# A change to a kernel

A Trainium2 kernel in raw Bass. Each change is traced through the code before it is run; then its result is given, and at the end why.

## The inputs

From the reference program:

~~~python
D_MODEL = 2048
BATCH = 1
SEQ = 256
DEPTH = 1
BRANCH_W = D_MODEL // 2
N_BRANCHES = 3
CONV_A_WIDTH = 31
ATT_PATTERNS = ((128, 1), (512, 4), (2048, 16))
ATT_GROUPS = len(ATT_PATTERNS)
ATT_HEADS = 8
ATT_HEAD_DIM = BRANCH_W // ATT_HEADS
ATT_W = ATT_GROUPS * ATT_HEADS * ATT_HEAD_DIM
ATT_BLOCK = 128
CONV_C_WIDTH = 3
OFF_Q = 2 * BRANCH_W
OFF_K = OFF_Q + ATT_W
OFF_V = OFF_K + ATT_W
OFF_C = OFF_V + ATT_W
OFF_G = OFF_C + 3 * BRANCH_W
N_IN = OFF_G + N_BRANCHES * D_MODEL
MOE_EXPERTS = 64
MOE_TOPK = 8
MOE_GROUPS = 8
MOE_TOPK_GROUPS = 4
MOE_FFN = D_MODEL // 8
MOE_SHARED_FFN = MOE_FFN
MOE_ROUTED_SCALE = 2.5
MOE_BLOCK = 128
LN_EPS = 1e-5
NEG_INF = -1e30
kernel_name = "hybrid_gated_conformer_dilated_shortconv_moe"
_drawn_inputs = setup_inputs
def setup_inputs(seed: int = 0) -> dict:
    key = jax.random.key(seed)
    ks = jax.random.split(key, 21)
    L, D, F = DEPTH, D_MODEL, MOE_FFN
    beta = (8.0 * DEPTH) ** -0.25
    def nrm(k, shape, scale):
        return jax.random.normal(k, shape, jnp.float32) * scale
    return {
        "x": nrm(ks[0], (BATCH, SEQ, D), 1.0),
        "w_in": nrm(ks[1], (L, D, N_IN), D ** -0.5),
        "conv_a_w": nrm(ks[2], (L, CONV_A_WIDTH, BRANCH_W), CONV_A_WIDTH ** -0.5),
        "conv_a_b": nrm(ks[3], (L, BRANCH_W), 0.01),
        "ln_a_g": 1.0 + nrm(ks[4], (L, BRANCH_W), 0.01),
        "ln_a_b": nrm(ks[5], (L, BRANCH_W), 0.01),
        "conv_c_w": nrm(ks[6], (L, CONV_C_WIDTH, BRANCH_W), CONV_C_WIDTH ** -0.5),
        "w_branch": nrm(ks[7], (L, N_BRANCHES, BRANCH_W, D), BRANCH_W ** -0.5),
        "w_out": nrm(ks[8], (L, D, D), D ** -0.5 * beta),
        "ln1_g": 1.0 + nrm(ks[9], (L, D), 0.01),
        "ln1_b": nrm(ks[10], (L, D), 0.01),
        "router_w": nrm(ks[11], (L, D, MOE_EXPERTS), D ** -0.5),
        "router_bias": nrm(ks[12], (L, MOE_EXPERTS), 0.01),
        "w_gate": nrm(ks[13], (L, MOE_EXPERTS, D, F), D ** -0.5),
        "w_up": nrm(ks[14], (L, MOE_EXPERTS, D, F), D ** -0.5),
        "w_down": nrm(ks[15], (L, MOE_EXPERTS, F, D), F ** -0.5 * beta),
        "ws_gate": nrm(ks[16], (L, D, MOE_SHARED_FFN), D ** -0.5),
        "ws_up": nrm(ks[17], (L, D, MOE_SHARED_FFN), D ** -0.5),
        "ws_down": nrm(ks[18], (L, MOE_SHARED_FFN, D), MOE_SHARED_FFN ** -0.5 * beta),
        "ln2_g": 1.0 + nrm(ks[19], (L, D), 0.01),
        "ln2_b": nrm(ks[20], (L, D), 0.01),
    }
def setup_inputs(seed=0):
    import zlib
    import numpy as np
    out = dict(_drawn_inputs(seed))
    spreads = {}
    factors = {'conv_a_b': 3.419, 'ln_a_g': 4.488, 'ln_a_b': 10.77, 'ln2_g': 33.893, 'ln2_b': 33.377}
    for name, (base, spread) in spreads.items():
        noise = np.random.default_rng([zlib.crc32(name.encode()), seed]).standard_normal(out[name].shape)
        drawn = base * np.exp(spread * noise) if base else spread * noise
        out[name] = __import__('jax').numpy.asarray(drawn.astype(out[name].dtype))
    for name, factor in factors.items():
        out[name] = (out[name] * factor).astype(out[name].dtype)
    return out
~~~

## The kernel

This version passes the check below. Parts that the changes do not touch are left out, as marked.

~~~python
from contextlib import ExitStack
import concourse.bass as bass
from concourse import mybir
P = 128
F32 = mybir.dt.float32
F32R = mybir.dt.float32r
I32 = mybir.dt.int32
U32 = mybir.dt.uint32
ACT = mybir.ActivationFunctionType
ALU = mybir.AluOpType
AX_X = mybir.AxisListType.X
KB = 1024
# ... lines 13 to 25 left out
RING = 6
class Unit:
    def __init__(self, base, length, i, j, sums_before=0):
        self.n = base + length * i + j
        self.ring = j % 4
# ... lines 31 to 35 left out
        self.first = isinstance(i, int) and base + length * i + j < 4
        self.first_bank = isinstance(i, int) and base + length * i + j < 2
def build(nc, x, w_in, conv_a_w, conv_a_b, ln_a_g, ln_a_b, conv_c_w, w_branch, w_out, ln1_g, ln1_b,
# ... lines 39 to 53 left out
    E = w_gate.shape[1]
# ... lines 55 to 66 left out
    with ctx:
        base0 = -(-nc.sbuf_base // 32) * 32
        def at(name, shape, dt, kb):
            return nc.alloc_sbuf_tensor_at(name, shape, dt, offset=base0 + int(kb * KB))
        def sem(name):
            return ctx.enter_context(nc.semaphore(name))
# ... lines 73 to 109 left out
        mean_var = tiny[:, 8:12].rearrange("p (a b) -> p a b", a=2)
        var_eps = tiny[:, 12:14]
        std = tiny[:, 14:16]
        rstd = tiny[:, 16:18]
        w_sum = tiny[:, 18:20]
        w_rcp = tiny[:, 20:22]
        tok_no = tiny[:, 22:24]
        chunk_sum = tiny[:, 24:32].rearrange("p (a c) -> p a c", a=2)
        squares = tiny[:, 32:34]
        minus_mean = tiny[:, 34:36]
        row_total = tiny[:, 36:38]
        eps = tiny[:, 38:39]
        merged_hi = at("merged_hi", [P, KT, TOK], F32R, 96)
        merged_lo = at("merged_lo", [P, KT, TOK], F32R, 112)
        acc = at("acc", [P, TT, D], F32, 144)
        ln_g = at("ln_g", [P, D], F32, 128)
        ln_b = at("ln_b", [P, D], F32, 136)
        ring = [at(f"ring{r}", [P, 2, 2048], F32, 16 * r) for r in range(RING)]
        h_hi = at("h_hi", [P, TT, D], F32R, 96)
        h_lo = at("h_lo", [P, TT, D], F32R, 112)
        h_turn = at("h_turn", [P, TT, D], F32, 176)
        y_hi = [at(f"y_hi{r}", [P, D], F32R, 128 + 8 * r) for r in range(2)]
# ... lines 132 to 138 stand in the diff
        ln2_gt = at("ln2_gt", [P, D], F32, 136)
        ln2_bt = at("ln2_bt", [P, D], F32, 184)
        centred = at("centred", [P, TT, D], F32, 160)
        square = at("square", [P, D], F32, 112)
        choice = at("choice", [P, TT, E], F32, 192)
        scores = at("scores", [P, TT, E], F32, 192.5)
        chosen = at("chosen", [P, TT, E], F32, 193)
        slot_of = at("slot_of", [P, TT, E], F32, 193.5)
        weight = at("weight", [P, TT, E], F32, 194)
        iota_slot = at("iota_slot", [P, TOK + SLOTS], F32, 194.5)
        bias_b = at("bias_b", [P, E], F32, 195.75)
        extra = at("extra", [P, E], F32, 195.75)
        job_ends = at("job_ends", [P, E], F32, 196)
        over_row = at("over_row", [P, E], F32, 196.25)
        count_of = at("count_of", [P, E], F32, 196.5)
        job_n = at("job_n", [P, 2, MAX_JOBS], F32, 196.75)
        job_expert = at("job_expert", [P, MAX_JOBS], I32, 197)
        job_first = at("job_first", [P, MAX_JOBS], I32, 197.125)
        quad_w = at("quad_w", [P, TT, 2, 4], F32R, 197.25)
        slot_w = at("slot_w", [P, 2], F32, 197.3125)
        top_in_group = at("top_in_group", [P, TT, N_ROUTE_GROUPS, 8], F32, 197.5)
        groups = at("groups", [P, TT, 16], F32, 198)
# ... lines 161 to 173 left out
        before = at("before", [P, P], F32, 205.75)
# ... lines 175 to 207 left out
        sh_down_v = ws_down.rearrange("e (t p) c -> e p t c", p=P)
        s_x = [sem(f"s_x{tt}") for tt in range(TT)]
        s_par, s_const, s_residue, s_turned, s_xhi, s_xlo = map(sem, (
            "s_par", "s_const", "s_residue", "s_turned", "s_xhi", "s_xlo"))
        s_raw = [sem(f"s_raw{r}") for r in range(2)]
        s_raw_first, s_hi_first, s_lo_first = map(sem, ("s_raw_first", "s_hi_first", "s_lo_first"))
        s_hi, s_lo, s_mm = map(sem, ("s_hi", "s_lo", "s_mm"))
        s_ev = [sem(f"s_ev{r}") for r in range(2)]
        s_scored, s_masked, s_exp, s_norm, s_pturn, s_pt, s_av, s_att = map(sem, (
            "s_scored", "s_masked", "s_exp", "s_norm", "s_pturn", "s_pt", "s_av", "s_att"))
        s_asig, s_glu, s_conv, s_asum, s_acent, s_asq, s_avar, s_astd, s_anorm, s_aout, s_apart = map(sem, (
            "s_asig", "s_glu", "s_conv", "s_asum", "s_acent", "s_asq", "s_avar", "s_astd", "s_anorm", "s_aout", "s_apart"))
        s_main, s_vout, s_summed, s_gsig, s_chsum, s_cbsum, s_rows, s_osum = map(sem, (
            "s_main", "s_vout", "s_summed", "s_gsig", "s_chsum", "s_cbsum", "s_rows", "s_osum"))
        s_ctap, s_gated, s_added, s_brhi, s_brlo, s_mturn, s_mhi, s_mlo = map(sem, (
            "s_ctap", "s_gated", "s_added", "s_brhi", "s_brlo", "s_mturn", "s_mhi", "s_mlo"))
        s_xr, s_lnp, s_var, s_std, s_scaled = map(sem, (
            "s_xr", "s_lnp", "s_var", "s_std", "s_scaled"))
        s_hturn, s_tokact, s_tokdve, s_hhi, s_hlo, s_rw, s_logit, s_score, s_chosen, s_count, s_counted, s_tab, s_bias = map(
            sem, ("s_hturn", "s_tokact", "s_tokdve", "s_hhi", "s_hlo", "s_rw", "s_logit", "s_score", "s_chosen", "s_count",
                  "s_counted", "s_tab", "s_bias"))
        s_tokturn, s_shgu, s_shsig, s_shhid, s_shturn, s_shht, s_shd, s_shacc = map(sem, (
# ... lines 230 to 236 stand in the diff
            "s_spread", "s_spreadt", "s_yhi", "s_ylo", "s_comb", "s_acc"))
        s_ln2p, s_done, s_turned_par, s_par_t, s_jobs, s_jobsel = map(sem, (
            "s_ln2p", "s_done", "s_turned_par", "s_par_t", "s_jobs", "s_jobsel"))
        s_stats, s_eps, s_rowchunk, s_yhic, s_yloc, s_mean, s_square, s_root, s_again, s_jobdone = map(sem, (
            "s_stats", "s_eps", "s_rowchunk", "s_yhic", "s_yloc", "s_mean", "s_square", "s_root", "s_again", "s_jobdone"))
        s_out = [sem(f"s_out{tt}") for tt in range(TT)]
        s_shifted = [sem(f"s_shifted{tt}") for tt in range(TT)]
        s_pool, s_dve = map(sem, ("s_pool", "s_dve"))
        BY_TOKEN = ("v0", "v1", "gb", "out")
        def seg(name, n, length, base, sums_before):
            return {"name": name, "n": n, "len": length, "base": base, "sums": sums_before,
                    "unroll": name in BY_TOKEN + ("aval", "cc")}
        segs, units, sums_units = [], 0, 0
        for name, n, length in (("qk0", 6, 4), ("v0", 3, 4), ("aval", CT // 4, 4), ("agate", CT // 4, 4),
                                ("qk1", 6, 4), ("v1", 3, 4), ("cc", CT // 4, 4), ("ch", CT // 4, 4),
                                ("cb", CT // 4, 4), ("gb", 3, 24), ("out", KT // 4, 4)):
            segs.append(seg(name, n, length, units, sums_units))
            units += n * length
            if name not in BY_TOKEN:
                sums_units += n * length
        at_seg = {s["name"]: s for s in segs}
        BASE_OUT = at_seg["out"]["base"]
# ... lines 259 to 263 left out
        def chunk(name, i, c):
            if name in ("v0", "v1"):
                col = OFF_Q + 2 * ATT_W + i * C + int(name[-1]) * (C // 2)
                return w_in_v[:, bass.ds(c * CT, CT), bass.ds(col, 512)]
            if name == "gb":
                if c % 3 == 2:
                    return w_branch_v[:, bass.ds(i * CT, CT), bass.ds(c // 3 * 512, 512)]
                return w_in_v[:, bass.ds(c % 3 * CT, CT), bass.ds(OFF_G + i * D + c // 3 * 512, 512)]
            if name == "out":
                return w_out_v[:, bass.ds(c * CT, CT), bass.ds(i * 512, 512)]
            if name in ("qk0", "qk1"):
                col = OFF_Q + i * C + int(name[-1]) * (C // 2) + c * 256
            elif name == "aval":
                col = i * 512 + c * 256
            elif name == "agate":
# ... lines 279 to 281 left out
            return w_in_v[:, :, bass.ds(col, 256)]
# ... lines 283 to 286 left out
        def tiles(ring, u, tok):
            if tok:
                return ring[:, u.ring, :].rearrange("p (t c) -> p t c", c=512)
            return ring[:, u.ring, :].rearrange("p (t c) -> p t c", t=KT)
        def is_first_unit(u):
            return isinstance(u.n, int) and u.n == 0
        def in_first_pair(u):
            return isinstance(u.n, int) and u.n < 2
# ... lines 295 to 300 left out
        def stream(eng, per_unit, evacuate, after, evicts_first=()):
            prev = None
            for s in segs:
                def body(i, s=s, prev=prev):
                    for j in range(s["len"]):
                        u = unit_of(s, i, j)
                        late = isinstance(i, int) and i == 0 and (s["name"], j) in evicts_first
# ... lines 308 to 311 left out
                        elif not (isinstance(i, int) and i == 0):
                            jj = s["len"] + j - 3
                            evacuate(s["name"], i - 1, jj, unit_of(s, i - 1, jj))
                        elif prev is not None:
                            jj = prev["len"] + j - 3
                            evacuate(prev["name"], prev["n"] - 1, jj, unit_of(prev, prev["n"] - 1, jj))
                        if late:
                            per_unit(s["name"], i, j, u)
                        after(s["name"], i, j)
                body(0)
                if s["unroll"]:
                    for i in range(1, s["n"]):
                        body(i)
                else:
                    with eng.Fori(1, s["n"]) as i:
                        body(i)
                prev = s
        LAST_OUT = KT // 4 - 1
        PAIRS = E // 2
        QUAD_SHARED = 5
        def unit_number(p, j, extra):
            return 6 * p + j + extra
        def unit_slot(j, extra):
# ... lines 335 to 342 stand in the diff
                body(q, 0)
            shared_down()
            with eng.Fori(QUAD_SHARED, QUADS - 1) as q:
                body(q, 1)
            body(QUADS - 1, 1)
        def is_first(q):
            return isinstance(q, int) and q == 0
        def is_last(q):
            return isinstance(q, int) and q == QUADS - 1
        def job_count(eng):
            eng.wait_ge(s_jobs, 1)
            return eng.value_load(jobs[0:1, 0:1], min_val=0, max_val=MAX_JOBS)
        def evacuated(eng, name):
            for r in range(2):
                eng.wait_ge(s_ev[r], at_seg[name]["sums"] // 2)
        def for_more_jobs(eng, n_jobs, job, then=None):
            with eng.If(n_jobs > 2):
                with eng.Fori(1, MAX_JOBS // 2) as i:
                    with eng.If(n_jobs > 2 * i):
                        job(i)
                if then is not None:
                    then()
        def job_tokens(i):
# ... lines 366 to 375 left out
        def _(sp):
            for tt in range(TT):
                sp.dma_start(x_rows[:, tt, :], x2[tt * P:(tt + 1) * P, :]).then_inc(s_x[tt], 16)
            def load_parameters():
                row = 0
                for v, k in ((conv_a_w[0, 0:16], 16), (conv_a_w[0, 16:TAPS_A], TAPS_A - 16), (conv_a_b, 1), (ln_a_g, 1),
                             (ln_a_b, 1), (conv_c_w[0], TAPS_C)):
                    sp.dma_start(par_rows[row:row + k, :], v).then_inc(s_par, 16)
                    row += k
            for s in segs:
                def body(i, s=s):
                    for c in range(s["len"] // 2):
                        u = unit_of(s, i, 2 * c)
                        if is_first_unit(u):
                            whole = raw[u.raw][:, :].rearrange("p (t c) -> p t c", t=KT)
                            for h, landed in enumerate((s_raw_first, s_raw[u.raw])):
                                part = slice(h * (KT // 2), (h + 1) * (KT // 2))
                                sp.dma_start(whole[:, part, :], chunk(s["name"], i, c)[:, part, :]).then_inc(landed, 16)
                            continue
                        if not u.first:
                            sp.wait_ge(s_lo, u.n - 2)
                        if by_token(s["name"]):
                            dst = raw[u.raw][:, :].rearrange("p (t c) -> p t c", t=CT)
                        else:
                            dst = raw[u.raw][:, :].rearrange("p (t c) -> p t c", t=KT)
                        sp.dma_start(dst, chunk(s["name"], i, c)).then_inc(s_raw[u.raw], 16)
                body(0)
                if s["name"] == "qk0":
                    load_parameters()
                with sp.Fori(1, s["n"]) as i:
                    body(i)
            for n, v in enumerate((sh_gate_v, sh_up_v)):
                sp.wait_ge(s_lo, units - 2 + 2 * n)
                sp.dma_start(ring[n][:, :, :].rearrange("p a m -> p (a m)"),
                             v[0:1, :, :].rearrange("e p m -> (e p) m")).then_inc(s_w[n], 16)
            sp.wait_ge(s_mm, units)
            def pair_source(j, e):
                if j < 4:
                    return (gate_v, up_v)[j // 2][e, :, bass.ds(j % 2 * 2048, 2048)]
                return down_v[e, :, bass.ds(j - 4, 1), :].rearrange("e p t c -> e p (t c)")
            def load_quad(q, extra):
# ... lines 417 to 428 stand in the diff
                            f = n - RING + 1
                            if f == 0:
# ... lines 431 to 438 stand in the diff
            quads(sp, load_quad, load_shared_down)
            def load_job(i):
                e = [sp.value_load(job_expert[0:1, bass.ds(2 * i + a, 1)], min_val=0, max_val=E - 1) for a in range(2)]
                for j in range(6):
                    sp.wait_ge(s_unit, unit_number(PAIRS + i, j, 1) - RING + 1)
                    r = unit_slot(j, 1)
                    for a in range(2):
                        sp.dma_start(ring[r][:, a, :], pair_source(j, bass.ds(e[a], 1)).rearrange("e p m -> (e p) m")
                                     ).then_inc(s_jobw[r], 16)
            n_jobs = job_count(sp)
            load_job(0)
            for_more_jobs(sp, n_jobs, load_job)
            for tt in range(TT):
                for half in range(2):
                    cols = slice(half * (D // 2), (half + 1) * (D // 2))
                    sp.wait_ge(s_out[tt], half + 1)
                    sp.dma_start(out2[tt * P:(tt + 1) * P, cols], acc[:, tt, cols]).then_inc(s_done, 16)
            sp.wait_ge(s_done, 16 * 4)
        @block.gpsimd
        def _(pool):
            pool.memset(ident[:, :], 0.0).then_inc(s_pool, 1)
            pool.memset(ones[:, :], 1.0).then_inc(s_const, 1)
# ... lines 461 to 510 left out
        def _(act):
# ... lines 512 to 532 left out
            def evacuate(name, i, j, u):
                main = ps_proj[u.bank][:, 0:TOK]
                if name in ("qk0", "qk1"):
                    both = q_k[:, bass.ds(i, 1), j, :]
                    act.wait_ge(s_mm, u.n + 1)
                    nc.scalar.activation(both.rearrange("p a c -> p (a c)"), main, ACT.Copy).then_inc(s_main, 1)
                elif name in ("v0", "v1"):
# ... lines 540 to 545 left out
                elif name == "aval":
                    dst = a_pad[:, bass.ds(4 * i + j, 1), TAPS_A - 1:].rearrange("p a c -> p (a c)")
                    if j == 0 and isinstance(i, int):
# ... lines 549 to 551 left out
                elif name == "agate":
                    act.wait_ge(s_summed, 4 * i + j + 1)
                    nc.scalar.activation(a_sig[j % 2][:, :], a_sig[j % 2][:, :], ACT.Sigmoid).then_inc(s_asig, 1)
                elif name == "cc":
                    if j < 3 and isinstance(i, int) and i == 0:
                        act.wait_ge(s_conv, CT * (TAPS_A - 1) + j + 1)
                    elif j == 3 and isinstance(i, int) and i == 0:
                        act.wait_ge(s_conv, CT * TAPS_A)
                    dst = c_pad[:, bass.ds(4 * i + j, 1), TAPS_C - 1:].rearrange("p a c -> p (a c)")
                    act.wait_ge(s_mm, u.n + 1)
                    nc.scalar.activation(dst, main, ACT.Copy).then_inc(s_main, 1)
                elif name == "gb" and j % 6 == 3:
# ... lines 564 to 602 left out
            def after(name, i, j):
                first = isinstance(i, int) and i == 0
# ... lines 605 to 642 left out
                nc.scalar.activation(xt[:, t:t + 4, tt * P:(tt + 1) * P],
                                     tok_bank[n].rearrange("p (t c) -> p t c", t=4), ACT.Copy).then_inc(s_tokact, 1)
            def round_rows(tt):
                act.wait_ge(s_hturn, tt + 1)
                nc.scalar.activation(h_hi[:, tt, :], h_turn[:, tt, :], ACT.Copy).then_inc(s_hhi, 1)
            root(0)
            for n in range(3):
                take_tokens(n)
            root(1)
            take_tokens(3)
            turn_rows(0)
            round_rows(0)
            turn_rows(1)
            for n in (4, 6):
                take_tokens(n)
            act.wait_ge(s_logit, 1)
            nc.scalar.activation(scores[:, :, :], swing[0][:, 0:TT * E].rearrange("p (a e) -> p a e", a=TT),
                                 ACT.Sigmoid).then_inc(s_score, 1)
            round_rows(1)
            def take_gathered(q, first, banks):
                for t in range(first, first + 4):
                    act.wait_ge(s_gathered, 8 * q + t + 1)
# ... lines 665 to 672 stand in the diff
                act.wait_ge(s_hturned, p + 1)
                nc.scalar.activation(ht[:, :, :], swing[0][:, 0:F].rearrange("p (f c) -> p f c", f=FT),
                                     ACT.Copy).then_inc(s_ht, 1)
            def take_spread(n):
                act.wait_ge(s_spread, n + 1)
# ... lines 678 to 684 stand in the diff
            for tt in range(TT):
                act.wait_ge(s_unit if tt else s_shgu, tt + 1)
                nc.scalar.activation(sh_hidden[tt][:, :], ps_proj[tt][:, 0:F], ACT.Silu).then_inc(s_shsig, 1)
            take_gathered(0, 0, first_banks)
            act.wait_ge(s_shturn, 1)
            for f in range(FT):
                nc.scalar.activation(sh_ht[f][:, :], swing[0][:, f * TOK:(f + 1) * TOK], ACT.Copy).then_inc(s_shht, 1)
            take_gathered(0, 4, first_banks)
            for tt in range(TT):
                act.wait_ge(s_tokturn, 4 * (tt + 1))
                nc.scalar.activation(acc[:, tt, :], acc[:, tt, :], ACT.Copy, scale=ALPHA).then_inc(s_scaled, 1)
            def quad(q, extra):
                silu(2 * q, 0, extra)
                if is_first(q):
                    take_spread(q)
                take_hidden(2 * q)
                if not is_first(q):
                    take_spread(q)
                take_rows(2 * q, 0, extra)
                silu(2 * q + 1, 1, extra)
                take_gathered(q + 1, 0, quad_banks)
                take_hidden(2 * q + 1)
                take_gathered(q + 1, 4, quad_banks)
                take_rows(2 * q + 1, 1, extra)
# ... lines 709 to 716 left out
            for c in range(4):
                if c < 3:
                    act.wait_ge(s_rowchunk, c + 1)
                else:
                    act.wait_ge(s_unit, unit_number(PAIRS + 1, 0, 1))
                nc.scalar.activation(y_hi[0][:, c * 512:(c + 1) * 512], y_bank[c], ACT.Copy).then_inc(s_yhic, 1)
            def one_job(i):
# ... lines 724 to 730 left out
                act.wait_ge(s_unit, unit_number(PAIRS + i + 1, 0, 1))
# ... lines 732 to 744 left out
        def _(dve):
# ... lines 746 to 778 left out
            def evacuate(name, i, j, u):
# ... lines 780 to 788 left out
                if name in ("qk0", "qk1"):
                    both = q_k[:, bass.ds(i, 1), j, :].rearrange("p a c -> p (a c)")
                    dve.wait_ge(s_main, mains(name, i, j))
                    nc.vector.tensor_tensor(both, rest, both, ALU.add).then_inc(s_ev[u.bank], 1)
                elif name == "aval":
                    dst = a_pad[:, bass.ds(4 * i + j, 1), TAPS_A - 1:].rearrange("p a c -> p (a c)")
                    dve.wait_ge(s_main, mains(name, i, j))
                    nc.vector.tensor_tensor(dst, rest, dst, ALU.add).then_inc(s_ev[u.bank], 1)
                elif name == "agate":
                    n = 4 * i + j
                    if not (isinstance(n, int) and n < 2):
# ... lines 800 to 803 left out
                elif name == "cc":
                    dst = c_pad[:, bass.ds(4 * i + j, 1), TAPS_C - 1:].rearrange("p a c -> p (a c)")
                    dve.wait_ge(s_main, mains(name, i, j))
                    nc.vector.tensor_tensor(dst, rest, dst, ALU.add).then_inc(s_ev[u.bank], 1)
                elif name == "ch":
                    n = 4 * i + j
                    if j == 0 and isinstance(i, int):
# ... lines 811 to 813 left out
                    y = branch[:, 2, bass.ds(n, 1), :].rearrange("p a c -> p (a c)")
                    nc.vector.tensor_reduce(y, both_sums, AX_X, ALU.add).then_inc(s_ev[u.bank], 1)
                    dve.wait_ge(s_ev[u.bank], u.bank_count + 1)
                    dst = c_pad[:, bass.ds(n, 1), TAPS_C - 1:].rearrange("p a c -> p (a c)")
                    nc.vector.tensor_tensor(dst, y, dst, ALU.mult).then_inc(s_chsum, 1)
                    dve.wait_ge(s_chsum, n + 1)
                    for k in range(TAPS_C):
                        v = c_pad[:, bass.ds(n, 1), k:k + TOK].rearrange("p a c -> p (a c)")
                        w = par[:, bass.ds(n, 1), TAPS_A + 3 + k:TAPS_A + 4 + k].rearrange("p a c -> p (a c)")
# ... lines 823 to 828 left out
                elif name == "cb":
                    n = 4 * i + j
                    if j == 0 and isinstance(i, int):
                        dve.wait_ge(s_att, 4 * HALF)
                    elif not (isinstance(n, int) and n < 2):
                        dve.wait_ge(s_cbsum, n - 1)
                    y = branch[:, 2, bass.ds(n, 1), :].rearrange("p a c -> p (a c)")
# ... lines 836 to 838 left out
            def evacuate_rows(name, i, j, u):
# ... lines 840 to 851 left out
                elif name == "out" and j == 3:
# ... lines 853 to 891 left out
            def conv_tap(tap, const):
# ... lines 893 to 897 left out
                for c in range(CT):
                    v = a_pad[:, c, bass.ds(tap, TOK)]
                    w = par[:, c, bass.ds(tap, 1)]
# ... lines 901 to 906 left out
            def after(name, i, j):
                first = isinstance(i, int) and i == 0
# ... lines 909 to 1039 left out
            def count_jobs():
                dve.wait_ge(s_counted, 1)
                step(nc.vector.tensor_scalar(extra[:, :], count_of[:, :], float(SLOTS), None, ALU.is_gt))
                for b in range(2, BLOCKS):
                    step(nc.vector.tensor_scalar(over_row[:, :], count_of[:, :], float(b * SLOTS), None, ALU.is_gt))
                    step(nc.vector.tensor_tensor(extra[:, :], extra[:, :], over_row[:, :], ALU.add))
                step(nc.vector.tensor_tensor_scan(job_ends[:, :], ones[:, 0:E], extra[:, :], 0.0, ALU.mult, ALU.add))
            def job_tables():
                numbers = iota_slot[:, 0:MAX_JOBS]
                step(nc.vector.tensor_tensor(job_table[:, :, :], job_ends[:, :].unsqueeze(1).to_broadcast([P, MAX_JOBS, E]),
                                             numbers.unsqueeze(2).to_broadcast([P, MAX_JOBS, E]), ALU.is_le))
                step(nc.vector.tensor_reduce(job_n[:, 0, :], job_table[:, :, :], AX_X, ALU.add))
                step(nc.vector.tensor_tensor(job_table[:, :, :], job_table[:, :, :],
                                             extra[:, :].unsqueeze(1).to_broadcast([P, MAX_JOBS, E]), ALU.mult))
                step(nc.vector.tensor_reduce(job_n[:, 1, :], job_table[:, :, :], AX_X, ALU.add))
                step(nc.vector.tensor_scalar(job_expert[:, :], job_n[:, 0, :], float(E - 1), None, ALU.min))
                step(nc.vector.tensor_tensor(job_n[:, 1, :], numbers, job_n[:, 1, :], ALU.subtract))
                step(nc.vector.tensor_scalar(job_n[:, 1, :], job_n[:, 1, :], 1.0, float(SLOTS), ALU.add, ALU.mult))
                step(nc.vector.tensor_scalar(job_n[:, 1, :], job_n[:, 1, :], float((BLOCKS - 1) * SLOTS), None, ALU.min))
                step(nc.vector.tensor_scalar(job_n[:, 0, :], job_n[:, 0, :], float(E), float(TOK), ALU.is_ge, ALU.mult))
                step(nc.vector.tensor_tensor(job_first[:, :], job_n[:, 1, :], job_n[:, 0, :], ALU.max))
                nc.vector.tensor_copy(jobs[:, :], job_ends[:, E - 1:E]).then_inc(s_jobs, 1)
            def select_quad(q, turned):
                if turned:
                    dve.wait_ge(s_spread, q)
                w = weight[:, :, bass.ds(4 * q, 4)]
                nc.vector.tensor_copy(quad_w[:, :, 0, :], w).then_inc(s_select, 1)
                for tt in range(TT):
                    nc.vector.tensor_tensor(select[:, tt, :].rearrange("p (a s) -> p a s", a=4),
                                            slot_of[:, tt, bass.ds(4 * q, 4)].unsqueeze(2).to_broadcast([P, 4, SLOTS]),
# ... lines 1070 to 1082 left out
            def product(p, k):
                dve.wait_ge(s_sig, p + 1)
                if not (isinstance(p, int) and p == 0):
# ... lines 1086 to 1100 left out
            def select_job(i):
                dve.wait_ge(s_spread, QUADS + i)
                for a in range(2):
                    e = dve.value_load(job_expert[0:1, bass.ds(2 * i + a, 1)], min_val=0, max_val=E - 1)
                    first = dve.value_load(job_first[0:1, bass.ds(2 * i + a, 1)], min_val=0, max_val=TOK)
                    for tt in range(TT):
                        nc.vector.tensor_scalar(select[:, tt, a * SLOTS:(a + 1) * SLOTS],
                                                iota_slot[:, bass.ds(first, SLOTS)],
                                                slot_of[:, tt, bass.ds(e, 1)], None, ALU.is_equal).then_inc(s_jobsel, 1)
                    nc.vector.tensor_copy(quad_w[:, :, 0, a:a + 1], weight[:, :, bass.ds(e, 1)]).then_inc(s_jobsel, 1)
                    dve.wait_ge(s_jobsel, 8 * i + 4 * a + 3)
                    nc.vector.tensor_tensor(quad_w[:, :, 1, a:a + 1], weight[:, :, bass.ds(e, 1)],
                                            quad_w[:, :, 0, a:a + 1].bitcast(F32), ALU.subtract).then_inc(s_jobsel, 1)
            weights_of_tokens()
            select_quad(0, False)
            leave_rows(1)
            for tt in range(TT):
                dve.wait_ge(s_shsig, tt + 1)
                nc.vector.tensor_tensor(sh_hidden[tt][:, :], ps_proj[tt][:, F:2 * F], sh_hidden[tt][:, :],
                                        ALU.mult).then_inc(s_shhid, 1)
            weights_of_slots(0, swing[1])
            def add_shared():
                dve.wait_ge(s_acc, 8 * (QUAD_SHARED - 1))
                for n in range(8):
                    if n < 7:
                        dve.wait_ge(s_shd, n + 1)
                    else:
                        dve.wait_ge(s_unit, unit_number(2 * QUAD_SHARED, 0, 1))
                    cols = acc[:, n // 4, n % 4 * 512:(n % 4 + 1) * 512]
                    nc.vector.tensor_tensor(cols, shared_bank[n], cols, ALU.add).then_inc(s_shacc, 1)
                dve.wait_ge(s_shacc, 8)
            def quad(q, extra):
                dve.wait_ge(s_slotw, 4 * (q + 1))
                product(2 * q, 0)
                if is_first(q):
                    count_jobs()
                    job_tables()
                else:
                    dve.wait_ge(s_scaled, 2)
                    if not (isinstance(q, int) and q == 1):
                        dve.wait_ge(s_acc, 8 * (q - 1))
                    add_up(8 * (q - 1), 0, rows_banks)
                    add_up(8 * (q - 1), 1, rows_banks)
                if is_last(q):
                    select_job(0)
                else:
                    select_quad(q + 1, True)
                take_rows(2 * q, 0)
                product(2 * q + 1, 1)
                weights_of_slots(q + 1, swing[0])
                take_rows(2 * q + 1, 1)
            quads(dve, quad, add_shared)
            n_jobs = job_count(dve)
            dve.wait_ge(s_slotw, 4 * (QUADS + 1))
            product(PAIRS, 0)
            dve.wait_ge(s_acc, 8 * (QUADS - 1))
            for tt in range(TT):
                add_up(8 * (QUADS - 1), tt, rows_banks)
            nc.vector.memset(eps, LN_EPS).then_inc(s_eps, 1)
            for c in range(4):
                dve.wait_ge(s_yhic, c + 1)
                cols = slice(c * 512, (c + 1) * 512)
                nc.vector.tensor_tensor(y_lo[0][:, cols], y_bank[c], y_hi[0][:, cols].bitcast(F32),
                                        ALU.subtract).then_inc(s_yloc, 1)
            dve.wait_ge(s_acc, 8 * QUADS)
            for tt in range(TT):
                for c in range(4):
                    n = 4 * tt + c
                    cols = acc[:, tt, c * 512:(c + 1) * 512]
                    dve.wait_ge(s_comb, 8 * QUADS + n + 1)
                    nc.vector.tensor_tensor_reduce(cols, last_bank[n % 4], cols, 1.0, 0.0, ALU.add, ALU.add,
                                                   chunk_sum[:, tt, c:c + 1]).then_inc(s_acc, 1)
            def one_job(i):
# ... lines 1174 to 1212 left out
        def _(pe):
# ... lines 1214 to 1262 left out
            def multiply_rows(name, i, j, u):
# ... lines 1264 to 1269 left out
                elif name == "gb":
# ... lines 1271 to 1273 left out
                    elif r == 0 and g == 1:
                        evacuated(pe, "gb")
                    elif r == 0:
                        pe.wait_ge(s_gsig, 2 * (g - 1))
                    elif r == 4 and g == 0:
                        pe.wait_ge(s_avar, 1)
                    elif r == 4 and g == 1:
                        pe.wait_ge(s_att, 4 * HALF)
                    elif r == 4:
# ... lines 1283 to 1289 left out
                else:
                    if i == 0:
                        pe.wait_ge(s_mlo, 2 * (j + 1))
                    elif i == 2 and j == 0:
                        pe.wait_ge(s_gated, 24)
                    by_rows(u, merged_hi, merged_lo, 4 * j, out_banks[i], j == 0, j == 3)
            def turn_merged(c):
# ... lines 1297 to 1299 left out
                elif c == 1:
                    pe.wait_ge(s_gated, 22)
                elif c == 2:
# ... lines 1303 to 1407 left out
            def last_columns(tt):
                for j in range(4):
# ... lines 1410 to 1416 left out
                    elif j == 3:
# ... lines 1418 to 1426 left out
            def logits(tt):
                for t in range(KT):
                    if t % 4 == 0 and tt == 0:
                        pe.wait_ge(s_tokact, t // 4 + 1)
                    elif t % 4 == 0:
# ... lines 1432 to 1435 left out
            def shared_in(n, tt):
                w = ring[n][:, :, :].rearrange("p a m -> p (a m)")
# ... lines 1438 to 1446 left out
            pe.wait_ge(s_w[0], 16)
# ... lines 1448 to 1451 left out
            shared_in(0, 1).then_inc(s_unit, 1)
# ... lines 1453 to 1460 left out
            pe.wait_ge(s_w[1], 16)
            shared_in(1, 0).then_inc(s_shgu, 1)
            shared_in(1, 1).then_inc(s_unit, 1)
# ... lines 1464 to 1487 left out
                                       sh_hidden[tt][:, f * P:(f + 1) * P], ident[:, :])
            ins.then_inc(s_shturn, 1)
            pe.wait_ge(s_xt, 4)
            gather_part(0, 4, 1, first_banks)
            pe.wait_ge(s_shht, 2)
            gather_part(0, 5, 3, first_banks)
            pe.wait_ge(s_xt, 7)
            slot_weights(swing[1])
            def shared_down():
                pe.wait_ge(s_w[0], 16 * unit_loads(2 * QUAD_SHARED, 0, 0))
                pe.wait_ge(s_xt, 8 * (QUAD_SHARED + 1))
                pe.wait_ge(s_hidden, 2 * QUAD_SHARED)
                for n in range(8):
                    tt, cols = n // 4, slice(n % 4 * 512, (n % 4 + 1) * 512)
                    if n == 3:
                        pe.wait_ge(s_slotw, 4 * (QUAD_SHARED + 1))
                    elif n == 4:
                        pe.wait_ge(s_yhi, 4 * QUAD_SHARED)
                        pe.wait_ge(s_ylo, 4 * QUAD_SHARED)
                    for f in range(FT):
                        ins = pe.matmul(shared_bank[n], sh_ht[f][:, tt * P:(tt + 1) * P], ring[0][:, f, cols],
                                        start=(f == 0), stop=(f == FT - 1))
# ... lines 1510 to 1524 stand in the diff
                    ins = pe.transpose(swing[0][:, f * P:(f + 1) * P], hidden[:, f * P:(f + 1) * P], ident[:, :])
                ins.then_inc(s_hturned, 1)
            def turn_select(k, tt, bank):
                return pe.transpose(bank[:, k * TOK + tt * P:k * TOK + (tt + 1) * P],
                                    select[:, tt, k * P:(k + 1) * P].bitcast(F32), ident[:, :])
            def turn_selects(bank):
                for k in range(2):
                    for tt in range(TT):
                        ins = turn_select(k, tt, bank)
# ... lines 1534 to 1543 stand in the diff
                for c in range(4):
                    for a in range(2):
                        ins = pe.matmul(y_bank[c][a * SLOTS:(a + 1) * SLOTS, :], ht[:, f, a * SLOTS:(a + 1) * SLOTS],
# ... lines 1547 to 1553 stand in the diff
                    if 4 * tt + c >= 2:
                        pe.wait_ge(s_acc, u - 1)
                    i = 0
                    for k in range(pairs):
                        for y in (y_hi[k], y_lo[k]):
                            ins = pe.matmul(banks[4 * tt + c], spread_t[:, k, tt * P:(tt + 1) * P], y[:, c * 512:(c + 1) * 512],
                                            start=(i == 0), stop=(i == 2 * pairs - 1))
                            i += 1
                    ins.then_inc(s_comb, 1)
            def quad(q, extra):
                p = 2 * q
                pe.wait_ge(s_xt, 8 * (q + 1))
                if extra:
                    pe.wait_ge(s_shacc, 8)
# ... lines 1568 to 1577 stand in the diff
                    pe.wait_ge(s_ylo, 2 * p)
                    combine(8 * (q - 1), 0, 2, rows_banks)
                if is_first(q):
                    pe.wait_ge(s_slotw, 4)
                    turn_selects(swing[1])
                turn_hidden(p)
                if not is_first(q):
                    combine(8 * (q - 1), 1, 2, rows_banks)
# ... lines 1586 to 1592 stand in the diff
                    pe.wait_ge(s_acc, 8 * q)
                for j in range(4):
                    gate_up(p, j, 1, extra, s_w[unit_slot(j, extra)], 16 * unit_loads(p, j, extra))
                if is_last(q):
                    pe.wait_ge(s_jobsel, 8)
                else:
                    pe.wait_ge(s_select, 4 * (q + 2))
                if is_first(q):
                    pe.wait_ge(s_spreadt, 1)
                gather_part(q + 1, 0, 4, quad_banks)
                pe.wait_ge(s_spreadt, q + 1)
                turn_hidden(p)
                gather_part(q + 1, 4, 4, quad_banks)
                pe.wait_ge(s_ht, p + 1)
                slot_weights(swing[0])
                for j in (4, 5):
                    down(p, j, extra, s_w[unit_slot(j, extra)], 16 * unit_loads(p, j, extra))
            quads(pe, quad, shared_down)
            n_jobs = job_count(pe)
            pe.wait_ge(s_xt, 8 * (QUADS + 1))
            pe.wait_ge(s_hidden, PAIRS - 1)
            for j in range(4):
                gate_up(PAIRS, j, 0, 1, s_jobw[unit_slot(j, 1)], 32)
# ... lines 1616 to 1625 left out
            for j in (4, 5):
                down(PAIRS, j, 1, s_jobw[unit_slot(j, 1)], 32, True)
# ... lines 1628 to 1639 left out
            def one_job(i):
# ... lines 1641 to 1661 left out
                for j in range(4):
                    gate_up(p, j, 0, 1, s_jobw[unit_slot(j, 1)], 32 * (i + 1))
                pe.wait_ge(s_slotw, 4 * (QUADS + 1) + 2 * i)
                turn_hidden(p)
                for j in (4, 5):
                    down(p, j, 1, s_jobw[unit_slot(j, 1)], 32 * (i + 1), more=True)
# ... lines 1668 to 1694 left out
~~~

## The check

Each version is built for the chip and then run in the instruction-level simulator with its race detector on. The run must end, and the outputs must be finite and agree with the reference within bounds. A version can fail by a data race, a semaphore race, a deadlock, NaN or inf, wrong values, a read of memory that it has not written, or a refusal by the build. The simulator fills memory that was never written with NaN and refuses most reads of bytes that still belong to an earlier tile.

## Change 1, to the kernel above

~~~diff
--- before.py
+++ after.py
@@ -132,7 +132,7 @@
         y_lo = [at(f"y_lo{r}", [P, D], F32R, 176 + 8 * r) for r in range(2)]
         sh_ht = [at(f"sh_ht{f}", [P, TOK], F32, kb) for f, kb in ((0, 192), (1, 197.5))]
         sh_hidden = [at(f"sh_hidden{r}", [P, F], F32, 203.5 + r) for r in range(2)]
-        first_gates = [at("first_gate0", [P, 2, 2048], F32, 128), at("first_gate1", [P, 2, 2048], F32, 176)]
+        first_downs = [at("first_down0", [P, 2, 2048], F32, 128), at("first_down1", [P, 2, 2048], F32, 176)]
         rw = at("rw", [P, KT, E], F32, 198.5)
         job_table = at("job_table", [P, MAX_JOBS, E], F32, 136)
         xt = at("xt", [P, KT, TOK], F32, 160)
@@ -230,7 +230,8 @@
             "s_tokturn", "s_shgu", "s_shsig", "s_shhid", "s_shturn", "s_shht", "s_shd", "s_shacc"))
         s_w = [sem(f"s_w{r}") for r in range(RING)]
         s_jobw = [sem(f"s_jobw{r}") for r in range(RING)]
-        s_first_gate = [sem(f"s_first_gate{j}") for j in range(2)]
+        s_first_down = [sem(f"s_first_down{j}") for j in range(2)]
+        s_first_rows = sem("s_first_rows")
         s_unit, s_select, s_gathered, s_xt, s_wmm, s_slotw, s_sig, s_hidden, s_hturned, s_ht = map(sem, (
             "s_unit", "s_select", "s_gathered", "s_xt", "s_wmm", "s_slotw", "s_sig", "s_hidden", "s_hturned", "s_ht"))
         s_spread, s_spreadt, s_yhi, s_ylo, s_comb, s_acc = map(sem, (
@@ -335,8 +336,12 @@
             return (j + extra) % RING
         def unit_loads(p, j, extra):
             return p + (j + extra) // RING + 1
-        def is_first_gate(p, j):
-            return isinstance(p, int) and p == 0 and j < 2
+        def is_first_pair(p):
+            return isinstance(p, int) and p == 0
+        def slot_and_loads(p, j, extra):
+            if is_first_pair(p):
+                return j + 2, 1
+            return unit_slot(j, extra), unit_loads(p, j, extra)
         def quads(eng, body, shared_down):
             body(0, 0)
             with eng.Fori(1, QUAD_SHARED) as q:
@@ -417,12 +422,12 @@
                 for k in range(2):
                     p = 2 * q + k
                     for j in range(6):
-                        if is_first_gate(p, j):
+                        if is_first_pair(p) and j >= 4:
                             continue
-                        n = unit_number(p, j, extra)
+                        n = j + 2 if is_first_pair(p) else unit_number(p, j, extra)
                         if not (isinstance(n, int) and n < RING):
                             sp.wait_ge(s_unit, n - RING + 1)
-                        r = unit_slot(j, extra)
+                        r = slot_and_loads(p, j, extra)[0]
                         sp.dma_start(ring[r][:, :, :], pair_source(j, bass.ds(2 * p, 2)).rearrange("e p m -> p e m")
                                      ).then_inc(s_w[r], 16)
                         if isinstance(n, int) and n in (RING - 1, RING):
@@ -431,8 +436,8 @@
                                 sp.wait_ge(s_shifted[1], 1)
                             else:
                                 sp.wait_ge(s_hlo, 2)
-                            sp.dma_start(first_gates[f][:, :, :], pair_source(f, bass.ds(0, 2)).rearrange("e p m -> p e m")
-                                         ).then_inc(s_first_gate[f], 16)
+                            sp.dma_start(first_downs[f][:, :, :], pair_source(4 + f, bass.ds(0, 2)).rearrange("e p m -> p e m")
+                                         ).then_inc(s_first_down[f], 16)
             def load_shared_down():
                 sp.wait_ge(s_unit, 12 * QUAD_SHARED - RING + 1)
                 sp.dma_start(ring[0][:, :, :], sh_down_v[0]).then_inc(s_w[0], 16)
@@ -665,8 +670,8 @@
                     nc.scalar.activation(xt[:, 2 * t:2 * t + 2, :].rearrange("p a c -> p (a c)"), banks[t],
                                          ACT.Copy).then_inc(s_xt, 1)
             def silu(p, k, extra):
-                act.wait_ge(s_unit, unit_number(p, 4, extra))
-                if not (isinstance(p, int) and p == 0):
+                act.wait_ge(s_unit, RING if is_first_pair(p) else unit_number(p, 4, extra))
+                if not is_first_pair(p):
                     act.wait_ge(s_hidden, p)
                 nc.scalar.activation(gate_sig[:, :], ps_proj[k][:, 0:F], ACT.Silu).then_inc(s_sig, 1)
             def take_hidden(p):
@@ -678,7 +683,10 @@
                 nc.scalar.activation(spread_t[:, :, :], swing[int(is_first(n))].rearrange("p (k c) -> p k c", k=2),
                                      ACT.Copy).then_inc(s_spreadt, 1)
             def take_rows(p, k, extra):
-                act.wait_ge(s_unit, unit_number(p + 1, 0, extra))
+                if is_first_pair(p):
+                    act.wait_ge(s_first_rows, 1)
+                else:
+                    act.wait_ge(s_unit, unit_number(p + 1, 0, extra))
                 for half in range(2):
                     nc.scalar.activation(y_hi[k][:, half * 1024:(half + 1) * 1024], y_half[half][:, :],
                                          ACT.Copy).then_inc(s_yhi, 1)
@@ -1510,15 +1518,14 @@
                     ins.then_inc(s_shd if n < 7 else s_unit, 1)
             def gate_up(p, j, k, extra, landed, count):
                 pe.wait_ge(landed, count)
-                w = first_gates[j] if is_first_gate(p, j) else ring[unit_slot(j, extra)]
+                w = ring[slot_and_loads(p, j, extra)[0]]
                 for t in range(KT // 2):
                     for a in range(2):
                         ins = pe.matmul(ps_proj[k][a * SLOTS:(a + 1) * SLOTS, j // 2 * F:(j // 2 + 1) * F],
                                         xt[:, j % 2 * (KT // 2) + t, (2 * k + a) * SLOTS:(2 * k + a + 1) * SLOTS],
                                         w[:, a, t * F:(t + 1) * F], start=(j % 2 == 0 and t == 0),
                                         stop=(j % 2 == 1 and t == KT // 2 - 1))
-                if not is_first_gate(p, j):
-                    ins.then_inc(s_unit, 1)
+                ins.then_inc(s_unit, 1)
             def turn_hidden(p):
                 pe.wait_ge(s_hidden, p + 1)
                 for f in range(FT):
@@ -1534,10 +1541,10 @@
                 ins.then_inc(s_spread, 1)
             def down(p, j, extra, landed, count, by_chunk=False, more=False):
                 pe.wait_ge(landed, count)
-                w = ring[unit_slot(j, extra)]
+                w = first_downs[j - 4] if is_first_pair(p) else ring[unit_slot(j, extra)]
                 if j == 4:
                     pe.wait_ge(s_ht, p + 1)
-                    if not (isinstance(p, int) and p == 0):
+                    if not is_first_pair(p):
                         pe.wait_ge(s_yhi, 2 * (p - more))
                         pe.wait_ge(s_ylo, 2 * (p - more))
                 f = j - 4
@@ -1547,7 +1554,10 @@
                                         w[:, a, c * 512:(c + 1) * 512], start=(f == 0), stop=(f == FT - 1))
                     if by_chunk and j == 5 and c < 3:
                         ins.then_inc(s_rowchunk, 1)
-                ins.then_inc(s_unit, 1)
+                if not is_first_pair(p):
+                    ins.then_inc(s_unit, 1)
+                elif j == 5:
+                    ins.then_inc(s_first_rows, 1)
             def combine(n, tt, pairs, banks):
                 for c in range(4):
                     u = n + 4 * tt + c
@@ -1568,10 +1578,8 @@
                 if not is_first(q):
                     pe.wait_ge(s_hidden, p - 1)
                 for j in range(4):
-                    if is_first_gate(p, j):
-                        gate_up(p, j, 0, extra, s_first_gate[j], 16)
-                    else:
-                        gate_up(p, j, 0, extra, s_w[unit_slot(j, extra)], 16 * unit_loads(p, j, extra))
+                    slot, loads = slot_and_loads(p, j, extra)
+                    gate_up(p, j, 0, extra, s_w[slot], 16 * loads)
                 if not is_first(q):
                     pe.wait_ge(s_slotw, 4 * (q + 1))
                     pe.wait_ge(s_yhi, 2 * p)
@@ -1586,7 +1594,10 @@
                     pe.wait_ge(s_ht, p + 1)
                     turn_selects(swing[0])
                 for j in (4, 5):
-                    down(p, j, extra, s_w[unit_slot(j, extra)], 16 * unit_loads(p, j, extra))
+                    if is_first_pair(p):
+                        down(p, j, extra, s_first_down[j - 4], 16)
+                    else:
+                        down(p, j, extra, s_w[unit_slot(j, extra)], 16 * unit_loads(p, j, extra))
                 p = 2 * q + 1
                 if not is_first(q):
                     pe.wait_ge(s_hidden, p - 1)
~~~

### Trace

1. Hunks, in order.
 - `first_gates` becomes `first_downs`, same bytes: two [P, 2, 2048] F32 buffers (16 KB each) at 128 KB and 176 KB.
 - `s_first_gate` becomes `s_first_down`; `s_first_rows` is new.
 - `is_first_gate` becomes `is_first_pair`; `slot_and_loads` gives slot j+2 and load 1 to pair 0.
 - `load_quad`: pair 0 skips j = 4, 5 and loads j = 0..3 as n = 2..5; the two extra loads bring `pair_source(4 + f, ...)`.
 - `silu` of pair 0 waits `s_unit` >= 6; `take_rows` of pair 0 waits `s_first_rows`.
 - `gate_up` always reads the ring and always increments `s_unit`.
 - `down` of pair 0 reads `first_downs`, drops its `s_unit` increments, and j = 5 increments `s_first_rows`.
 - The two call sites in PE's `quad` follow.

2. Do the `s_unit` numbers still add up? The shared gate and up give 2 (`shared_in(0, 1).then_inc(s_unit, 1)` and `shared_in(1, 1).then_inc(s_unit, 1)`). Pair 0 then gives 4 from `gate_up` j = 0..3 and none from `down`, so 6. Before, it gave j = 2, 3 plus downs 4, 5, also 4. Pair 1 begins at number 6 in both. `silu(0)` waiting for `RING` = 6 means all four gate and up parts are done. `silu(1)` waits `unit_number(1, 4, 0)` = 10 = 6 + 4. The counts agree.

3. Ring slots and loads. n = 2, 3, 4, 5 go without a wait to slots 2..5, first load each, and PE waits 16 * 1 on `s_w[2..5]`. Pair 1, j = 0 has n = 6, waits `s_unit` >= 1, slot 0, and `unit_loads(1, 0, 0)` = 2, the shared gate being the first load. Pair 1, j = 2 has n = 8, slot 2, and waits `s_unit` >= 3, which is the gate part j = 0 that used slot 2. j = 3 waits 4, j = 4 waits 5, j = 5 waits 6: each is the reader of the slot it overwrites. Pair 2, j = 0 has n = 12 and waits 7. The ring closes.

4. Could the loads starve PE? The queue order is n = 2..5, then `first_downs[0]` after `s_shifted[1]`, then n = 6 after `s_unit` >= 1, then `first_downs[1]` after `s_hlo` >= 2. `down(0, 4)` and `down(0, 5)` need only those two. The later n = 7 needs `s_unit` >= 2. All these increments come from shared work and row work before quad 0, so pair 0's downs are not needed by their own loads. No cycle appears.

5. `take_rows` of pair 0 on ScalarE used to wait `s_unit` >= 6, the second down. It now waits `s_first_rows` >= 1, put on the last matmul of j = 5, c = 3. The Trainium skill's TensorE page says matmuls complete in program order, so that one increment covers both downs. `y_hi[0]` lies at 128..136 KB, inside `first_downs[0]`, and is written only after that wait. It is safe against the reads of the downs. `y_hi[1]`, at 136..144 KB, is written in `take_rows(1, 1, 0)`, later in the same ACT order, after `s_unit` >= 12, so it is safe too. The body of the VectorE `take_rows` that would write `y_lo[0]` is left out, so its wait is not judged here.

6. Who else uses the bytes of `first_downs` while they are live? The live window moved: formerly the gate parts were read at the start of pair 0. Now the bytes must survive until after `turn_hidden(0)` and `s_ht` >= 1. Among the printed names, candidates at 128..144 KB are `ln_g`, `ln_b`, `y_hi`, `ln2_gt` and `job_table`. `first_downs[0]` is loaded behind `s_shifted[1]`, which stands where the old load stood. `ln2_gt` belongs to the final normalisation, whose load is in unprinted lines. `job_table` needs a closer look.

7. `job_table = at("job_table", [P, MAX_JOBS, E], F32, 136)`. `job_n` is [P, 2, MAX_JOBS] F32 at 196.75 with the next name at 197, so 256 bytes, and MAX_JOBS is at most 32; E = 64. At 32 the table is 32 * 64 * 4 = 8192 bytes, 136..144 KB. Even a smaller table begins at 136 KB. `first_downs[0][:, 1, :]` is exactly 136..144 KB: the second expert's down rows for f = 0.

8. When is `job_table` written? VectorE's `quad(0)` runs: `dve.wait_ge(s_slotw, 4 * (q + 1))`, `product(2 * q, 0)`, then, under `is_first(q)`, `count_jobs()` and `job_tables()`. `count_jobs` waits `s_counted` >= 1, and the first table op writes `job_table[:, :, :]`. Then a reduce reads it, a multiply writes it again, and a second reduce reads it. None of the printed lines waits on `s_first_rows`, on `s_first_down`, or on `s_yhi`. The DVE `take_rows(2 * q, 0)` comes only after `job_tables()` and `select_quad(1, True)`.

9. What did order these accesses before? `product(0, 0)` waits `s_sig` >= 1, ACT's silu waits `s_unit`, and that followed the gate matmuls of j = 0, 1, the last readers of `first_gates`. So the table came after the reads. Now the same chain reaches only the gate and up matmuls, which read ring slots 2..5. It says nothing about `first_downs[0]`.

10. Can anything on the PE side put the downs ahead of the table? PE in quad 0 goes `turn_selects`, then `turn_hidden(0)`, which waits `s_hidden` >= 1. That increment is made by `product(0, 0)` itself. Then come ACT's `take_hidden`, `s_ht` >= 1, and `down(0, 4)` with `w = first_downs[0]`, reading `w[:, a, c * 512:(c + 1) * 512]` for a = 0 and 1. So the downs start after `product(0, 0)` by way of ACT, and VectorE goes straight on to the table. The two are siblings after `s_hidden`; no semaphore leads from the downs to the table or the other way before the reads.

11. Does the load of `first_downs[0]` also meet the table? `sp.dma_start(first_downs[f][:, :, :], ...)` for f = 0 waits only `s_shifted[1]`. Its landing is awaited by PE through `s_first_down[0]`, not by VectorE before the table, so the DMA write and the VectorE write at 136 KB are unordered as well. Previously PE's wait on the gate load sat ahead of `s_unit`, and so ahead of `s_sig`. If the table is written after landing, the second expert's weights for pair 0 become 0/1 flags and counts; values would be wrong also, but finite.

12. The other half, 176..192 KB. `first_downs[1]` lands after `s_hlo` >= 2, hence after `h_turn` is done with. `y_lo` reuses it in the VectorE `take_rows`; `xt` ends at 176 KB. No `job_table` byte lies there, so no second fault is visible. Operand kinds in the new matmuls are the same SBUF weights as ring tiles, legal for TensorE.

13. Weighing: counts, slots and the wait for the rows hold, and nothing hangs. The fault is the overlap of `first_downs[0][:, 1, :]` with `job_table`: VectorE writes it with nothing ordering it against the DMA that fills those bytes and the TensorE reads in `down(0, 4)`. The missing order exists on every schedule, and the race detector should meet it before any comparison of outputs. The corrupted weights rank second. The forecast is a data race in quad 0.

Verdict before the run: it fails with a data race (chance of passing: 4 in 100).

### Result

The version read memory that it had not written, or went out of bounds.

~~~text
RuntimeError: Attempt to read data for sbuf tensor first_down0_106 (id: 63) accessed memory that's potentially conflicting with
  - job_table_109 (line 70, 
~~~

## Trying a fix

Steps 7 to 11 found this: the refused read is of `first_down0_106`, whose upper half `job_table_109` overwrote; the message is cut after "line 70,". VectorE needs the end of pair 0's downs, `s_first_rows`, before `job_tables()`; a wait there requires no guess at free bytes.

~~~diff
--- before.py
+++ after.py
@@ -1143,4 +1143,5 @@
                 if is_first(q):
                     count_jobs()
+                    dve.wait_ge(s_first_rows, 1)
                     job_tables()
                 else:
~~~

The wait puts the table after the load and both downs, because TensorE awaited the landing. Those downs need `product(0, 0)`, ScalarE's `take_hidden(0)` and the two loads, all independent of the table, so no cycle appears. `s_first_rows` has one increment, and two waiters are harmless. The remaining risk is a left-out VectorE wait or another user of 128 to 144 KB; the printed order makes that small. Chance of passing: 90 in 100.

The patched version passed the check.

The run confirms that one wait clears the refusal, though the patched version was not run on a chip. The patch cures the fault: the table's first write now follows the landing of both loads and the reads of both downs. It gives up the overlap of `job_tables()` with pair 0's downs and also holds back `select_quad(1, True)`, which does not use the table. By the printed lines the wait and the table could both stand below that call.

## Why change 1 failed

The rule that decides the case is the check's own: most reads of bytes that belong to another tile are refused, this one among them. Before the change these bytes held gate parts, whose reads precede `s_sig`, so the table came later. The new reads have no such link, and in this run the table was written first.

A chip could be harmed (not run): the overview page of the Trainium skill says engines are ordered only by semaphores, so the downs may multiply table counts in place of weights.

The trace in hindsight. Steps 7 to 10 reached the real cause. Step 13 named the wrong report: "the race detector should meet it before any comparison of outputs". It compared the race only with wrong values and never with the check's other printed rule, the refusal of a read of bytes that belong to another tile.

Following the run in time would have raised that rival. After `product(0, 0)` VectorE needs only the `count_jobs` ops, while the downs wait for PE transposes and a ScalarE copy, so the table plausibly claims the bytes before `down(0, 4)` reads them. Which report comes first is not fixed by the printed lines, so a certain data race was too strong.

Step 11 holds. Its second overlap, the load against the table, follows from the printed waits, but the message does not report it. The patched version orders that too, since the downs wait for the load and VectorE waits for the downs.

To carry over. When a change gives a shared address to data that is read later than what it held before, find every other name on those bytes and check that the two uses are ordered: either its first write waits for the new last read, or the new data's first write waits for its last use. If the other name can be written between the new data's write and its last read, weigh the tile-ownership refusal beside the race.
